# A change to a kernel

A Trainium2 kernel in raw Bass. Each change is traced through the code before it is run; then its result is given, and at the end why.

## The inputs

From the reference program:

~~~python
D_MODEL = 1024
BATCH = 1
SEQ = 256
DEPTH = 2
DEC_BATCH = 8
DEC_SEQ = 4
PAST_LEN = 2048
PAGE_SIZE = 128
RET_HEADS = 8
RET_DK = 64
RET_DV = 128
GLA_HEADS = 4
GLA_DK = 128
GLA_DV = 256
GLA_GATE_RANK = 16
GLA_GATE_NORM = 16.0
RWKV_HEADS = 16
RWKV_HD = 64
RWKV_W = RWKV_HEADS * RWKV_HD
RWKV_DECAY_RANK = 64
RWKV_A_RANK = 64
RWKV_GATE_RANK = 128
RWKV_GN_EPS = 64e-5
D_FF = 2816
N_EXPERTS = 8
TOP_K = 2
N_BRANCH = 3
CHUNK = 64
ROPE_BASE = 10000.0
EPS = 1e-6
RET_PROJ = 2 * RET_HEADS * RET_DK + 2 * RET_HEADS * RET_DV
GLA_PROJ = 2 * GLA_HEADS * GLA_DK + 2 * GLA_HEADS * GLA_DV + GLA_GATE_RANK
RWKV_PROJ = 3 * RWKV_W + RWKV_DECAY_RANK + RWKV_A_RANK + RWKV_GATE_RANK
MERGE_COLS = N_BRANCH * D_MODEL
IN_COLS = RET_PROJ + GLA_PROJ + RWKV_PROJ + MERGE_COLS
kernel_name = 'hybrid_retention_rwkv7_gla_decoder_step'
~~~

The reference program's inputs, by name, type and shape:

~~~text
x_prompt: float32 [1, 256, 1024]
x_sample: float32 [8, 4, 1024]
state_ret: float32 [2, 8, 8, 64, 128]
state_gla: float32 [2, 8, 4, 128, 256]
state_rwkv: float32 [2, 8, 16, 64, 64]
state_shift: float32 [2, 8, 3328]
norm_mix: float32 [2, 1024]
norm_ffn: float32 [2, 1024]
w_in: float32 [2, 1024, 12560]
gla_gk_up: float32 [2, 16, 512]
gla_gk_bias: float32 [2, 512]
gla_norm_w: float32 [2, 256]
rwkv_mu: float32 [2, 3328]
rwkv_w0: float32 [2, 1024]
rwkv_w_up: float32 [2, 64, 1024]
rwkv_a0: float32 [2, 1024]
rwkv_a_up: float32 [2, 64, 1024]
rwkv_g_up: float32 [2, 128, 1024]
rwkv_kk_scale: float32 [2, 1024]
rwkv_ka: float32 [2, 1024]
rwkv_rk: float32 [2, 16, 64]
rwkv_ln_w: float32 [2, 1024]
rwkv_ln_b: float32 [2, 1024]
w_branch: float32 [2, 3, 1024, 1024]
w_out: float32 [2, 1024, 1024]
ffn_w1: float32 [1, 1024, 2816]
ffn_w3: float32 [1, 1024, 2816]
ffn_w2: float32 [1, 2816, 1024]
moe_router: float32 [1, 1024, 8]
moe_w1: float32 [1, 8, 1024, 2816]
moe_w3: float32 [1, 8, 1024, 2816]
moe_w2: float32 [1, 8, 2816, 1024]
norm_final: float32 [1024]
~~~

## The kernel

This version passes the check below. Parts that the changes do not touch are left out, as marked.

~~~python
from contextlib import ExitStack, contextmanager
import numpy as np
import concourse.bass as bass
from concourse import mybir
F32 = mybir.dt.float32
U32 = mybir.dt.uint32
U8 = mybir.dt.uint8
ALU = mybir.AluOpType
ACT = mybir.ActivationFunctionType
D = 1024
DEPTH = 2
NP = 256
NB, NT = 8, 4
NS = NB * NT
T = NP + NS
# ... lines 16 to 26 left out
NE = 8
CAP = 88
FIXED = NE - 1
MAXP = 1 + (2 * T - 1) // CAP
NFF = NE + 1
# ... lines 32 to 34 left out
RING = 8
# ... lines 36 to 49 left out
FF_SLABS = UP_SLABS + DOWN_SLABS
# ... lines 51 to 54 left out
GT = NS // 2
UP = NP + GT + CH
LEVELS64 = LEVELS[:-1]
def constants():
# ... lines 59 to 62 left out
    c["ones"] = np.ones((128, 128))
# ... lines 64 to 95 left out
    c["ingroup"] = ((r % NS < GT) & (r % NS // NT == np.arange(NB // 2)[None, :])) * 1.0
    keep = np.ones(T); keep[[0, 128]] = 0; keep[NP::NT] = 0
# ... lines 98 to 101 left out
    c["inseq4"] = ((p[:, None] % NS) // NT == p[:, None] // NS + 4 * np.arange(2)[None, :]) * 1.0
    c["valid"] = np.stack([np.ones(128), np.ones(128), p < NS], 1)
    c["nowhere"] = (c["valid"] - 1) * 1e6
    c["column"] = np.tile(np.arange(float(CAP)), (128, 1))
# ... lines 106 to 118 left out
    rows = np.arange(128) % CH
    sample = (rows[:, None] < GT) & (np.arange(CH)[None, :] < GT)
    first, first_x, second = m[0][rows, :CH], m[0].T[rows, :CH], m[1][rows, :CH]
    m += [x[rows, :CH] for x in m[:len(LEVELS64)]] + [x.T[rows, :CH] for x in m[:len(LEVELS64)]]
    m += [first_x, first_x, first_x & sample, (first & sample)[:, :GT], (second & sample)[:, :GT]]
    row, tok = rows[:, None], np.arange(GT)[None, :]
    same_seq = (row < NS) & (row % NS < GT) & (row % NS // NT == tok // NT) & (row // NS == 0)
    later = (row // NS == 1) & (row % NS < GT) & (row % NS // NT == tok // NT)
    m += [same_seq & (row < tok), same_seq & (row <= tok), later & (row % NS <= tok)]
# ... lines 128 to 140 left out
        sig = Signals(nc, name)
# ... lines 142 to 148 left out
def build(nc, xT_in, w_mix, w_lora, w_rank, w_gkup, vec_in, vecf_in, router_in, w_ff, s_ret, s_gla, s_rw,
# ... lines 150 to 152 left out
    xT = sb("xT", [128, KT, T])
# ... lines 154 to 158 left out
    ring = sb("ring", [128, RING, KT, 128])
# ... lines 160 to 163 left out
    router = sb("router", [128, KT, NE])
    ctl = sb("ctl", [128, MAXP + 1], U32)
# ... lines 166 to 169 left out
    psum = nc.alloc_psum_tensor("psum", [128, 8 * 512], F32)
    bank = [psum[:, 512 * i:512 * i + 512] for i in range(8)]
# ... lines 172 to 174 left out
    ident, ones, headones, eye64 = cst("ident"), cst("ones"), cst("headones"), cst("eye64")
# ... lines 176 to 189 left out
    def settle(eng):
        eng.sem_inc(settled, 1)
# ... lines 192 to 206 left out
    class Between:
        def __init__(self, slabs):
            self.products = self.emit(slabs)
        def emit(self, slabs):
            for wait, s, out, rhs in slabs:
                wait()
                for k in range(KT):
                    mm = nc.tensor.matmul(out, ring[:, s, k, :], rhs[:, k, :], start=(k == 0), stop=(k == KT - 1))
                    if k == KT - 1:
                        mm.then_inc(slab_done, 1)
# ... lines 217 to 221 left out
    SAMPLE = slice(NP, T)
# ... lines 223 to 230 left out
    slab_in = [nc.alloc_semaphore(name=f"slab_in{s}") for s in range(RING)]
    slab_done = nc.alloc_semaphore(name="slab_done")
# ... lines 233 to 241 left out
    def fills_before(layer, s):
        return layer * (fills(len(STREAM), s) + len(range(s, FF_SLABS, RING)))
    def load_group(sp, p, g):
        n = STREAM[p][1]
        for s in range(n):
            sp.wait_ge(slab_done, g * n + (slabs_before(layer, p) - n + s + 1))
            sp.dma_start(ring[:, s], w_mix[layer, g * n + (BASE[p] + s)]).then_inc(slab_in[s], 16)
    def load_first_group(sp, p, start=0):
        before = STREAM[p - 1][1] if p else 0
        for s in range(start, STREAM[p][1]):
            if p:
                sp.wait_ge(slab_done, slabs_before(layer, p) - before + min(s + 1, before))
            sp.dma_start(ring[:, s], w_mix[layer, BASE[p] + s]).then_inc(slab_in[s], 16)
    def load_next_layer(sp):
        for s in range(RING):
            last_use = max(range(s, FF_SLABS, RING))
            sp.wait_ge(slab_done, slabs_before(layer, len(STREAM)) + last_use + 1)
            sp.dma_start(ring[:, s], w_mix[layer + 1, s]).then_inc(slab_in[s], 16)
    def load_rank(sp, layer, i):
        sp.dma_start(wr[:, i % 2, :], w_rank[layer, i]).then_inc(rank_in[i % 2], 16)
    def slab_arrived(pe, p, g, s):
        pe.wait_ge(slab_in[s], (g + (fills_before(layer, s) + fills(p, s) + 1)) * 16)
    def load_ff_slab(sp, e, j, s, done, n=KT):
        sp.wait_ge(slab_done, done)
        sp.dma_start(ring[:, s, 0:n], w_ff[e, j, :, 0:n]).then_inc(slab_in[s], 16)
    def slab_products(pe, s, out, rhs, n=KT, k0=0, last=KT):
        for k in range(n):
            x = rhs[k0 + k] if isinstance(rhs, list) else rhs[:, k0 + k, :]
            mm = nc.tensor.matmul(out, ring[:, s, k, :], x, start=(k0 + k == 0), stop=(k0 + k == last - 1))
        mm.then_inc(slab_done, 1)
    def narrow_products(pe, s, out, rhs, n=KT, k0=0, last=KT):
        for k in range(n):
            for c in range(2):
                mm = nc.tensor.matmul(out[64 * c:64 * c + 64], ring[:, s, k, 64 * c:64 * c + 64], rhs[:, k0 + k, :],
                                      start=(k0 + k == 0), stop=(k0 + k == last - 1))
        mm.then_inc(slab_done, 1)
# ... lines 278 to 284 left out
    def mix_row(dve, sig, n, row, step, mu, out):
# ... lines 286 to 290 left out
        tail = slice(1 + NP, ROW)
# ... lines 292 to 299 left out
    def retention(nc, block, sig, layer, projected):
# ... lines 301 to 303 left out
        qd = w(128 + NS)
# ... lines 305 to 317 left out
        B = bank
# ... lines 319 to 335 left out
        def _(pe):
            pe.wait_ge(projected("bank_free"), 3 * RING)
            with pe.Fori(0, PAIRS) as i:
# ... lines 339 to 349 left out
                for h in range(2):
                    mm = nc.tensor.transpose(B[3][0:NS, 128 * h:128 * h + 128], vst[:, h, SAMPLE], ident)
# ... lines 352 to 356 left out
                nc.tensor.transpose(B[4][0:NS, 256:384], kr[:, SAMPLE], ident).then_inc(sig("kT"), 1)
                for h in range(2):
                    for t in range(2):
                        c = slice(128 * t, 128 * t + 128)
                        nc.tensor.matmul(B[h][:, c], heads_of(kr, h)[:, c],
                                         heads_of(qr, h)[:, c], start=True, stop=True)
                for h in range(2):
                    mm = nc.tensor.matmul(B[h][0:NS, SAMPLE], heads_of(kr, h)[:, SAMPLE],
# ... lines 365 to 377 left out
                for h in range(2):
                    nc.tensor.matmul(B[h][:, 0:128], vtok[:, 0, h, :], att[:, h, 0, :], start=True, stop=True)
                    nc.tensor.matmul(B[h][:, SAMPLE], vtokS[0:NS, h, :], attS[0:NS, h, :], start=True, stop=False)
# ... lines 381 to 401 left out
                for b in range(NB):
                    for h in range(2):
                        mm = nc.tensor.matmul(heads_of(B[3 + b // 4], h)[:, 128 * (b % 4):128 * (b % 4) + 128],
                                              kseq[0:NS, b, 64 * h:64 * h + 64], vtokS[0:NS, h, :],
# ... lines 406 to 410 left out
                for h in range(2):
                    mm = nc.tensor.matmul(B[2 + 3 * h][:, 0:T], ones, osq[:, h, :], start=True, stop=True)
# ... lines 413 to 415 left out
        def _(act):
            grant(act, sig("evac"), by=2)
            with act.Fori(0, PAIRS) as i:
                def evacuate(j):
                    act.wait_ge(slab_done, i * 6 + (slabs_before(layer, S_GLA) + j + 1))
                    settle(act)
# ... lines 422 to 425 left out
                nc.scalar.activation(vst, proj[:, bass.ds(i * 2 + 8, 2), :], ACT.Copy).then_inc(sig("vst"), 1)
                nc.scalar.activation(gate, proj[:, bass.ds(i * 2 + 16, 2), :], ACT.Copy).then_inc(sig("gate"), 1)
# ... lines 428 to 431 left out
                nc.scalar.activation(vtokS[0:NS], B[3][0:NS, 0:256].rearrange("p (h d) -> p h d", h=2),
# ... lines 433 to 451 left out
                nc.scalar.preload_act_table_set("natural_log_exp_and_others")
        @block.vector
        def _(dve):
            grant(dve, sig("y"))
            with dve.Fori(0, PAIRS) as i:
# ... lines 457 to 467 left out
                nc.vector.tensor_tensor(ktok, B[4][:, 0:256].rearrange("p (t h d) -> p t h d", t=2, h=2),
                                        rep(wide(cst("kdecP")[:, bass.ds(i * 2, 2)].unsqueeze(2), 64), 1, 2), ALU.mult)
                nc.vector.tensor_tensor(ktokS[0:NS], B[4][0:NS, 256:384].rearrange("p (h d) -> p h d", h=2),
                                        wide(cst("kdecS")[0:NS, bass.ds(i * 2, 2)].unsqueeze(2), 64),
                                        ALU.mult).then_inc(sig("ktok"), 1)
                dve.wait_ge(sig("scores"), i + 1)
                for h in range(2):
                    nc.vector.tensor_tensor(att[:, h], B[h][:, 0:NP].rearrange("p (t q) -> p t q", t=2),
                                            rep(dmP[:, i * 2 + h, :], 1, 2), ALU.mult)
                    ins = nc.vector.tensor_tensor(attS[0:NS, h, :], B[h][0:NS, SAMPLE], dmS[0:NS, i * 2 + h, :],
# ... lines 478 to 480 left out
                nc.vector.tensor_tensor(kseq[0:NS], rep(ktokS[0:NS].rearrange("p h d -> p (h d)"), 1, NB),
                                        wide(cst("inseq")[0:NS].unsqueeze(2), 128), ALU.mult).then_inc(sig("kseq"), 1)
# ... lines 483 to 497 left out
                nc.vector.tensor_tensor(y_ret[:, bass.ds(i * 2, 2), :], c1, gate,
                                        ALU.mult).then_inc(sig("y"), 1)
    def gated_linear(nc, block, sig, layer, retained):
# ... lines 501 to 513 left out
        B = bank
# ... lines 515 to 527 left out
        def copies(ap):
            return ap.rearrange("p (g t) -> p g t", t=NS)
        @block.sync
        def _(sp):
            def next_slab(i, s):
                if i + 1 < GLA_H:
                    sp.wait_ge(slab_done, i * 6 + (slabs_before(layer, S_RW) + s + 1))
                    sp.dma_start(ring[:, s], w_mix[layer, (i + 1) * 6 + (BASE[S_RW] + s)]).then_inc(slab_in[s], 16)
# ... lines 536 to 557 left out
        def _(pe):
# ... lines 559 to 561 left out
            def scores(i, L):
# ... lines 563 to 571 left out
                for t in range(2):
                    c = slice(128 * t, 128 * t + 128)
                    last = mm(B[L % 2][:, c], kk[:, c], qq[:, c], start=True, stop=True)
                if L == 0 or LEVELS[L - 1] <= 2:
                    last = mm(B[L % 2][0:NS, 256:288], kk[:, SAMPLE], qq[:, SAMPLE], start=True, stop=True)
                last.then_inc(sig("scores"), 1)
            def square_sum(i):
                pe.wait_ge(sig("o"), 2 * i + 2)
                pe.wait_ge(sig("stS"), NB * i + NB)
                for h in range(2):
                    last = mm(B[2][:, 0:T], ones, osq[:, h, :], start=(h == 0), stop=(h == 1))
                last.then_inc(sig("ss"), 1)
            def values_to_tokens(i):
# ... lines 585 to 589 left out
                for h in range(2):
                    for r in range(4):
                        last = mm(B[3][NS * r:NS * r + NS, 128 * h:128 * h + 128], v(i, h)[:, SAMPLE], ident,
# ... lines 593 to 604 left out
            def output(i, h):
                ob, f = B[h], slice(128 * h, 128 * h + 128)
# ... lines 607 to 612 left out
                mm(ob[:, SAMPLE], vtokS[0:NS, f], attS[0:NS, :], start=True, stop=False)
                for b in range(NB):
                    n = slice(NP + NT * b, NP + NT * b + NT)
# ... lines 616 to 620 left out
            def sample_states(i):
                pe.wait_ge(sig("kseq"), i + 1)
                pe.wait_ge(sig("fin"), i + 1)
                for n in range(2):
                    for r in range(4):
                        rows = slice(NS * r, NS * r + NS)
                        last = mm(B[2 + r][:, 256 * n:256 * n + 256], kseq[rows, n, :], vtokS[rows, :],
# ... lines 628 to 650 left out
        def _(act):
# ... lines 652 to 665 left out
            def rw_row(i, j):
                act.wait_ge(slab_done, i * 6 + (slabs_before(layer, S_RW) + j + 1))
# ... lines 668 to 721 left out
        def _(dve):
# ... lines 723 to 751 left out
            def take(i, L):
# ... lines 753 to 755 left out
                if L == 0:
# ... lines 757 to 760 left out
                    tt(attS[0:NS], ps[0:NS, 256:288], ident[0:NS, 0:NS], ALU.mult)
                    tt(att, both, rep(ident, 1, 2), ALU.mult).then_inc(sig("att"), 1)
                else:
                    dve.wait_ge(sig("att"), NL * i + L)
                    mask = level_mask(LEVELS[L - 1])
                    if LEVELS[L - 1] <= 2:
                        pred(attS[0:NS], mask[0:NS, 0:NS], ps[0:NS, 256:288])
# ... lines 768 to 836 left out
    def rwkv(nc, block, sig, layer):
        w = Work()
        r_ = Work(ring[:, 4:8].rearrange("p s k n -> p (s k n)"))
# ... lines 840 to 863 left out
        P1, P2, W, XX, P3, E = bank[0:6]
        LORA_W, LORA_A, LORA_G = P1, P2, P3
        SIDE_BANK = bank[6], bank[7]
# ... lines 867 to 884 left out
        def group(g):
            return slice(NP + GT * g, NP + GT * g + GT)
        def window(g, first=0):
            return slice(NP + GT * g - first, NP + GT * g - first + CH)
# ... lines 889 to 914 left out
        def _(pe):
# ... lines 916 to 954 left out
            def scores_rest(i):
# ... lines 956 to 974 left out
                for h, g in TILES:
                    last = mm(half(BY_HEAD2[h], g)[:, 3 * CH + 3 * GT:4 * CH], half(kt, h)[:, window(g, NS)],
# ... lines 977 to 1184 left out
        def _(act):
# ... lines 1186 to 1197 left out
            def gates(i):
                act.wait_ge(slab_done, i * 4 + (slabs_before(layer, S_SIDE) + 2))
# ... lines 1200 to 1204 left out
                nc.scalar.preload_act_table_set("natural_log_exp_and_others")
# ... lines 1206 to 1228 left out
            def take(i, ps, done, out, in_):
                act.wait_ge(sig(ps), i + 1)
                ac(out, in_, cp).then_inc(sig(done), 1)
# ... lines 1232 to 1284 left out
        def _(dve):
# ... lines 1286 to 1326 left out
            def to_chunk_end(i):
                dve.wait_ge(sig("eend"), i + 1)
                for n, (src, dst) in enumerate(((bt, bh), (kt, kh))):
                    tt(chunks(dst), chunks(src), wide(eend[:, 0:4].unsqueeze(2), CH), ALU.mult)
                    last = tt(bk[:, :, NS * n:NS * n + GT].rearrange("p g (b t) -> p g b t", t=NT),
# ... lines 1332 to 1378 left out
            def side_gate(i):
                dve.wait_ge(slab_done, i * 4 + (slabs_before(layer, S_SIDE) + 3))
                tt(merged[:, i, :], SIDE_BANK[0][:, 0:T], gate[:, 0, :], ALU.mult).then_inc(sig("side_used"), 1)
            def side_add(i):
                dve.wait_ge(slab_done, i * 4 + (slabs_before(layer, S_SIDE) + 4))
# ... lines 1384 to 1433 left out
            then(copy(Pk[:, :, NS:NS + GT], rep(eye64[:, 0:GT], 1, 2)), "padded", 2)
# ... lines 1435 to 1488 left out
    def arrived(pe, s, g):
        pe.wait_ge(slab_in[s], (fills_before(layer, s) + fills(len(STREAM), s) + 1 + g) * 16)
    def mix_out(nc, block, sig, layer, delta):
# ... lines 1492 to 1495 left out
        SUM, OUT, DOWN, LG = bank[7], bank[4:7], bank[4:6], bank[0]
# ... lines 1497 to 1499 left out
        def _(sp):
            load_group(sp, S_RW_OUT, 1)
            load_first_group(sp, S_OUT)
            if dense:
                for j in range(FF_SLABS):
                    load_ff_slab(sp, 0, j, j % RING, FF0 + j - RING + 1, slab_width(j))
# ... lines 1506 to 1511 left out
            else:
                for j in range(RING):
                    load_ff_slab(sp, 1, j, j, FF0 + j - RING + 1)
        @block.tensor
        def _(pe):
            def logits(k):
# ... lines 1518 to 1520 left out
                last = nc.tensor.matmul(LG[0:NE, 0:T], router[:, k, :], xT[:, k, :], start=(k == 0), stop=(k == KT - 1))
                if k == KT - 1:
                    last.then_inc(sig("logits"), 1)
            for n in range(2 * RING):
                m = n // 2
                slab_arrived(pe, S_RW_OUT, n // RING, n % RING)
# ... lines 1527 to 1529 left out
                for k in range(KT):
                    if n == 1:
                        pe.wait_ge(delta("y"), k + 1)
                    mm = nc.tensor.matmul(bank[n % 4][:, 0:T], ring[:, n % RING, k, :], x[k], start=(k == 0),
                                          stop=(k == KT - 1))
                mm.then_inc(slab_done, 1)
            for s in range(RING):
# ... lines 1537 to 1539 left out
                for k in range(KT):
                    if s == 0:
                        pe.wait_ge(sig("merged"), k + 1)
                    mm = nc.tensor.matmul(OUT[s % 3][:, 0:T], ring[:, s, k, :], merged[:, k, :],
                                          start=(k == 0), stop=(k == KT - 1))
                mm.then_inc(slab_done, 1)
# ... lines 1546 to 1548 left out
            nc.tensor.matmul(SUM[:, 0:T], ones, sqacc, start=True, stop=False)
# ... lines 1550 to 1552 left out
            nc.tensor.matmul(SUM[:, 0:T], ones, sq[:, 1, :], start=False, stop=True).then_inc(sig("sum"), 1)
# ... lines 1554 to 1556 left out
            if dense:
                for n in range(UP_SLABS):
                    f = n // 2
                    arrived(pe, n % RING, n // RING)
                    if f >= 2:
                        pe.wait_ge(sig("product" if n % 2 else "silu"), f - 1)
                    for k in range(KT):
                        if n == 0:
                            pe.wait_ge(sig("normed"), k + 1)
                        mm = nc.tensor.matmul(bank[n % 4][:, 0:T], ring[:, n % RING, k, :], hT[:, k, :],
                                              start=(k == 0), stop=(k == KT - 1))
                    mm.then_inc(slab_done, 1)
                for m in range(KT):
                    if m >= 2:
                        pe.wait_ge(sig("mixed"), KT + m - 1)
                    for c in range(3):
# ... lines 1573 to 1575 left out
                        arrived(pe, j % RING, j // RING)
                        slab_products(pe, j % RING, DOWN[m % 2][:, 0:T], hid, n=6 if c == 2 else KT, k0=KT * c, last=FT)
        @block.scalar
        def _(act):
            ac = nc.scalar.activation
            def square(n):
# ... lines 1582 to 1584 left out
                ac(sq[:, n % 2, :], xT[:, n % KT, :], ACT.Square).then_inc(sig("square"), 1)
            for m in range(KT):
                act.wait_ge(slab_done, slabs_before(layer, S_RW_OUT) + 2 * m + 1)
                if m >= 2:
                    act.wait_ge(sig("part"), m - 1)
                ac(gate[:, m % 2, :], bank[2 * m % 4][:, 0:T], ACT.Sigmoid).then_inc(sig("gate"), 1)
            nc.scalar.preload_act_table_set("natural_log_exp_and_others")
# ... lines 1592 to 1597 left out
            if dense:
                for f in range(FT):
                    act.wait_ge(slab_done, FF0 + 2 * f + 1)
                    if f >= 2:
                        act.wait_ge(sig("product"), f - 1)
                    ac(act1[:, f % 2, :], bank[2 * f % 4][:, 0:T], ACT.Silu).then_inc(sig("silu"), 1)
# ... lines 1604 to 1606 left out
        def _(dve):
            tt, stt = nc.vector.tensor_tensor, nc.vector.scalar_tensor_tensor
            def add_slab(n, src):
                tt(xT[:, n % KT, :], xT[:, n % KT, :], src, ALU.add).then_inc(sig("mixed"), 1)
# ... lines 1611 to 1617 left out
            if not dense:
                tt(router[:, :, :], router[:, :, :], wide(vec[:, V_FFN:V_FFN + KT].unsqueeze(2), NE),
                   ALU.mult).then_inc(sig("router"), 1)
            for m in range(KT):
                n = 2 * m + 1
                dve.wait_ge(slab_done, slabs_before(layer, S_RW_OUT) + n + 1)
                dve.wait_ge(sig("gate"), m + 1)
                tt(part[:, m % 2, :], bank[n % 4][:, 0:T], gate[:, m % 2, :], ALU.mult).then_inc(sig("part"), 1)
                dve.wait_ge(sig("part"), m + 1)
                tt(merged[:, m, :], merged[:, m, :], part[:, m % 2, :], ALU.add).then_inc(sig("merged"), 1)
            for s in range(RING):
                dve.wait_ge(slab_done, slabs_before(layer, S_OUT) + s + 1)
# ... lines 1630 to 1632 left out
            if dense:
                dve.wait_ge(sig("rs"), 1)
                for k in range(KT):
                    stt(out=hT[:, k, :], in0=xT[:, k, :], scalar=vec[:, V_FFN + k:V_FFN + k + 1], in1=rs, op0=ALU.mult,
                        op1=ALU.mult).then_inc(sig("normed"), 1)
                for f in range(FT):
                    n = 2 * f + 1
                    dve.wait_ge(slab_done, FF0 + n + 1)
                    dve.wait_ge(sig("silu"), f + 1)
                    tt(hid[:, f, :], bank[n % 4][:, 0:T], act1[:, f % 2, :], ALU.mult).then_inc(sig("product"), 1)
                for m in range(KT):
                    dve.wait_ge(slab_done, FF0 + UP_SLABS + 3 * m + 3)
# ... lines 1645 to 1649 left out
    def experts(nc, block, sig, layer, merge, rs):
        w = Work()
        w.at = 8 * T
        htok, htok2 = w(2, D), w(2, 128)
        slot, base, gate2, weight = w(2, 3), w(2, 3), w(2, 3), w(3)
        lgn = w(T)
        lg, best, pick8 = w(3, NE), w(3, NE), w(3, NE).bitcast(U32)
        idx, hot, member, place_of, over = w(3, NE), w(2, 3, NE), w(3, NE), w(3, NE), w(3, NE)
        placed, more_of, extra = w(2, 3, NE), w(2, 3, NE), w(2, 3)
        ex, den = w(3), w(3)
        total, npass, more, end, first = w(NE), w(NE), w(NE), w(NE), w(NE)
        before, ctlf = w(MAXP, NE), w(MAXP + 1)
        pick = w(2, 3, CAP)
        gather, gated = w(3, CAP), w(3, CAP)
        scatter = w(T)
        hg, hid = w(KT, CAP), w(FT, CAP)
        act1, oT, otok = w(2, CAP), w(2, CAP), w(2, 128)
        lnv = w(T)
        sq = hid.rearrange("p f c -> p (f c)")[:, 0:4 * T].rearrange("p (n t) -> p n t", n=4)
        down_ring = proj[:, :, :].rearrange("p n t -> p (n t)")[:, 0:6 * D].rearrange("p (s k n) -> p s k n", s=6, k=KT)
        DRING = 6
        down_in = [sig(f"down_in{s}") for s in range(DRING)]
# ... lines 1672 to 1677 stand in the diff
            return eng.value_load(ctl[0:1, MAXP:MAXP + 1], min_val=1, max_val=MAXP)
        def count(p, per, k):
            i, done = p
            return i * per + (done * per + k)
        def column_of(v, n):
            return wide(v.unsqueeze(2), n)
        @block.sync
        def _(sp):
            def freed_up(p, n):
                if n >= RING:
                    return count(p, FF_SLABS, FF0 + n - RING + 1)
                return count(p, FF_SLABS, FF0 - FF_SLABS + max(range(n, UP_SLABS, RING)) + 1)
            def load_up(p, e, n):
                load_ff_slab(sp, e, n, n % RING, freed_up(p, n))
            def load_down(p, e, d):
                if d >= DRING:
                    sp.wait_ge(slab_done, count(p, FF_SLABS, FF0 + UP_SLABS + d - DRING + 1))
                else:
                    sp.wait_ge(slab_done, count(p, FF_SLABS, FF0 - DRING + d + 1))
                n = slab_width(UP_SLABS + d)
                sp.dma_start(down_ring[:, d % DRING, 0:n], w_ff[e, UP_SLABS + d, :, 0:n]).then_inc(down_in[d % DRING], 16)
            for q in range(FIXED):
                p = 0, q
                for d in range(DRING):
# ... lines 1702 to 1723 stand in the diff
                sp.wait_ge(sig("normed"), k + 2)
                sp.dma_start(yT_out[:, k:k + 2, :], hT[:, k:k + 2, :]).then_inc(sig("stored"), 16)
            sp.wait_ge(sig("stored"), 4 * 16)
        @block.tensor
        def _(pe):
            mm = nc.tensor.matmul
            def logits_to_tokens():
                pe.wait_ge(sig("lgn"), 1)
                for i in range(2):
                    nc.tensor.transpose(LT[:, NE * i:NE * i + NE], lgn[0:NE, 128 * i:128 * i + 128], ident[0:NE, 0:NE])
                for r in range(4):
                    mm(LT[NS * r:NS * r + NS, 2 * NE:3 * NE], lgn[0:NE, SAMPLE], ident[0:NE, 0:NE], start=True, stop=True)
                for i in range(2):
                    mm(LT[:, NE * (3 + i):NE * (4 + i)], rs[0:1, 128 * i:128 * i + 128], ones[0:1, 0:NE], start=True,
                       stop=True)
                for r in range(4):
                    last = mm(LT[NS * r:NS * r + NS, 5 * NE:6 * NE], rs[0:1, SAMPLE], ones[0:1, 0:NE], start=True,
                              stop=True)
                last.then_inc(sig("lt"), 1)
            def tokens(i):
                for k in range(KT):
                    last = nc.tensor.transpose(bank[2 + 2 * i + k // 4][:, 128 * (k % 4):128 * (k % 4) + 128],
                                               xT[:, k, 128 * i:128 * i + 128], ident)
                last.then_inc(sig("htok_ps"), 1)
            def sample_tokens():
                for k in range(KT):
                    r = k % 4
                    last = mm(bank[6][NS * r:NS * r + NS, 128 * (k // 4):128 * (k // 4) + 128], xT[:, k, SAMPLE], ident,
                              start=True, stop=True)
                last.then_inc(sig("htok_ps"), 1)
            def ranks():
                pe.wait_ge(sig("member"), 1)
                for i in range(3):
                    o = RANK[:, NE * i:NE * i + NE]
                    for j in range(i):
                        mm(o, ones, member[:, j, :], start=(j == 0), stop=False)
                    if i < 2:
                        mm(o, cst("strict"), member[:, i, :], start=(i == 0), stop=True)
                for r in range(4):
                    mm(RANK[NS * r:NS * r + NS, 2 * NE:3 * NE], cst("strict")[0:NS, 0:NS], member[0:NS, 2, :], start=False,
                       stop=True)
                for j in range(3):
# ... lines 1766 to 1786 stand in the diff
                per = len(range(s, UP_SLABS, RING))
                fill = fills_before(layer, s) + fills(len(STREAM), s) + done * per + n // RING + 1
                pe.wait_ge(slab_in[s], turn * 16 + (i * (per * 16) + fill * 16))
                pe.wait_ge(sig("w3_free" if n % 2 else "w1_free"), turn * (RING // 2) + count(p, FT, n // 2 + 1))
                if n in (2, 3):
                    pe.wait_ge(sig("oT"), count(p, KT, n - 1))
                narrow_products(pe, s, bank[n % 4][:, 0:CAP], hg)
            def scatter_matrix(p):
                pe.wait_ge(sig("gated"), count(p, 1, 1))
                pe.wait_ge(sig("w3_free"), count(p, FT, FT + 1))
                for i, (a, n) in enumerate(TILES):
                    last = nc.tensor.transpose(SC[0:CAP, a:a + n], gated[0:n, i, :], ident[0:n, 0:n])
                last.then_inc(sig("scatter_ps"), 1)
            def down(p, t, m):
                i, done = p
                pe.wait_ge(sig("oT"), t * 2 + count(p, KT, m + 1))
                for c in range(3):
                    d = 3 * m + c
                    pe.wait_ge(down_in[d], t * 16 + (i * 64 + (done * 64 + 16)))
                    n = 6 if c == 2 else KT
                    for k in range(n):
                        for h in range(2):
                            last = mm(DOWN[m][64 * h:64 * h + 64, 0:CAP], down_ring[:, d, k, 64 * h:64 * h + 64],
                                      hid[:, KT * c + k, :], start=(KT * c + k == 0), stop=(KT * c + k == FT - 1))
                    last.then_inc(slab_done, 1)
            def add_up(p, t, m):
                if m == 0:
                    pe.wait_ge(sig("hg"), count(p, 1, 2))
                pe.wait_ge(sig("otok"), t * 2 + count(p, KT, m + 1))
                pe.wait_ge(sig("added"), t * 2 + count(p, KT, m + 1))
                mm(ADD[:, 0:T], otok[0:CAP, m % 2, :], scatter[0:CAP, :], start=True, stop=True).then_inc(sig("sc_ps"), 1)
            def to_tokens(p, t, m):
                pe.wait_ge(sig("oT"), t * 2 + count(p, KT, m + 2))
                nc.tensor.transpose(OTOK[0:CAP, 0:128], oT[:, (m + 1) % 2, :], ident).then_inc(sig("otok_ps"), 1)
            def expert(p):
                pe.wait_ge(sig("hg"), count(p, 1, 1))
                settle(pe)
                with pe.Fori(0, UP_SLABS // RING) as g:
                    for n in range(RING):
                        up(p, n, g)
                for n in range(UP_SLABS // RING * RING, UP_SLABS):
                    up(p, n, 0)
                scatter_matrix(p)
                pe.wait_ge(sig("otok"), count(p, KT, 1))
                pe.wait_ge(sig("added"), count(p, KT, 1))
                gather_tokens(count(p, 1, 2))
                pe.wait_ge(sig("w3_free"), count(p, FT, FT + 2))
                settle(pe)
                with pe.Fori(0, KT // 2) as t:
                    for m in range(2):
                        down(p, t, m)
                        add_up(p, t, m)
                        to_tokens(p, t, m)
            def square_sum(k):
                pe.wait_ge(sig("square"), k + 1)
                last = mm(SUM[:, 0:T], ones, sq[:, k % 4, :], start=(k == 0), stop=(k == KT - 1))
                last.then_inc(sig("summed"), 1)
            logits_to_tokens()
            for i in range(2):
# ... lines 1846 to 1854 stand in the diff
            with pe.Fori(0, rest) as i:
                expert((i, FIXED))
            LAST = rest * KT + FIXED * KT
            pe.wait_ge(sig("otok"), LAST + 1)
            pe.wait_ge(sig("added"), LAST + 1)
            mm(ADD[:, 0:T], otok[0:CAP, 0, :], scatter[0:CAP, :], start=True, stop=True).then_inc(sig("sc_ps"), 1)
            pe.wait_ge(sig("oT"), LAST + 2)
            nc.tensor.transpose(OTOK[0:CAP, 0:128], oT[:, 1, :], ident).then_inc(sig("otok_ps"), 1)
            for k in range(3):
                square_sum(k)
            pe.wait_ge(sig("otok"), LAST + 2)
            pe.wait_ge(sig("added"), LAST + 2)
            mm(ADD[:, 0:T], otok[0:CAP, 1, :], scatter[0:CAP, :], start=True, stop=True).then_inc(sig("sc_ps"), 1)
            for k in range(3, KT):
                square_sum(k)
        @block.scalar
        def _(act):
            ac, cp = nc.scalar.activation, ACT.Copy
            def silu(p, f):
                act.wait_ge(slab_done, count(p, FF_SLABS, FF0 + 2 * f + 1))
                if f == 0:
                    settle(act)
                act.wait_ge(sig("w3_free"), count(p, FT, f + 1))
                ac(act1[:, f % 2, :], bank[2 * f % 4][:, 0:CAP], ACT.Silu).then_inc(sig("w1_free"), 1)
            def take_down(p, m):
# ... lines 1880 to 1886 stand in the diff
                act.wait_ge(sig("otok_ps"), count(p, KT, m + 1))
                ac(otok[0:CAP, (m + 1) % 2, :], OTOK[0:CAP, 0:128], cp).then_inc(sig("otok"), 1)
            def expert(p):
                for f in range(FT):
                    silu(p, f)
                nc.scalar.preload_act_table_set("natural_log_exp_and_others")
                for m in range(KT):
                    take_down(p, m)
                    if m == 1:
                        take_scatter(p)
                    take_tokens(p, m)
            def square(k):
                if k >= 4:
                    act.wait_ge(sig("summed"), k - 3)
                ac(sq[:, k % 4, :], xT[:, k, :], ACT.Square).then_inc(sig("square"), 1)
            grant(act, sig("w1_free"), sig("oT"), by=2)
            grant(act, sig("otok"))
            for i in range(2):
                act.wait_ge(sig("htok_ps"), i + 1)
                for b in range(2):
                    ac(htok[:, i, 512 * b:512 * b + 512], bank[2 + 2 * i + b], cp)
# ... lines 1908 to 1913 stand in the diff
                expert((i, 0))
            rest = passes(act)
            with act.Fori(0, rest) as i:
                expert((i, FIXED))
            LAST = rest * KT + FIXED * KT
            act.wait_ge(sig("added"), LAST + 1)
            settle(act)
            for k in range(2):
                square(k)
            act.wait_ge(sig("otok_ps"), LAST + 1)
            ac(otok[0:CAP, 1, :], OTOK[0:CAP, 0:128], cp).then_inc(sig("otok"), 1)
            for k in range(2, KT):
                if k >= KT - 2:
                    act.wait_ge(sig("added"), LAST + (k - KT + 4))
                square(k)
            act.wait_ge(sig("summed"), KT)
            ac(lnv, SUM[:, 0:T], ACT.Ln, scale=1.0 / D, bias=eps).then_inc(sig("lnv"), 1)
            act.wait_ge(sig("lnv"), 1)
            ac(lgn, lnv, ACT.Exp, scale=-0.5).then_inc(sig("rs"), 1)
        @block.vector
        def _(dve):
            tt, ts, stt = nc.vector.tensor_tensor, nc.vector.tensor_scalar, nc.vector.scalar_tensor_tensor
            copy, reduce = nc.vector.tensor_copy, nc.vector.tensor_reduce
# ... lines 1937 to 1943 left out
            def equal():
                return tt(pick.rearrange("p c i n -> p (c i) n"), rep(cst("column"), 1, 6), column_of(flat(slot), CAP),
# ... lines 1946 to 1948 left out
            tt(lgn[0:NE], LG[0:NE, 0:T], rs[0:NE], ALU.mult).then_inc(sig("lgn"), 1)
            dve.wait_ge(sig("lt"), 1)
            then(copy(lg, LT[:, 0:3 * NE].rearrange("p (i e) -> p i e", i=3)))
# ... lines 1952 to 1956 left out
            tt(ex, best[:, :, 1], best[:, :, 0], ALU.subtract).then_inc(sig("dif"), 1)
            dve.wait_ge(sig("dif"), 1)
            then(copy(idx, pick8))
            choice = idx[:, :, 0:2].rearrange("p i c -> p c i")
            for c in range(2):
                last = tt(hot[:, c], rep(cst("iota8"), 1, 3), column_of(idx[:, :, c], NE), ALU.is_equal)
            then(last)
            tt(member, hot[:, 0], hot[:, 1], ALU.add).then_inc(sig("member"), 1)
            ts(base, choice, float(CAP), None, ALU.mult)
            copy(weight, LT[:, 3 * NE:6 * NE:NE])
            dve.wait_ge(sig("rank"), 1)
            then(ts(over, RANK[:, 0:3 * NE].rearrange("p (i e) -> p i e", i=3), float(CAP), 1e6, ALU.is_ge, ALU.mult))
            then(tt(place_of, over, RANK[:, 0:3 * NE].rearrange("p (i e) -> p i e", i=3), ALU.add))
            for c in range(2):
                last = tt(placed[:, c], hot[:, c], place_of, ALU.mult)
            then(last)
            then(reduce(flat(slot), placed.rearrange("p c i e -> p (c i) e"), mybir.AxisListType.X, ALU.add))
            then(tt(slot, slot, base, ALU.add))
            copy(total, RANK[:, 3 * NE:4 * NE])
            then(equal())
            then(tt(gather, pick[:, 0], pick[:, 1], ALU.add))
            tt(gather, gather, column_of(weight, CAP), ALU.mult).then_inc(sig("picked"), 1)
# ... lines 1979 to 1991 stand in the diff
            tt(gate2[:, 1, :], gate2[:, 0, :], ex, ALU.mult)
            then(ts(npass, total, float(CAP), None, ALU.is_gt))
            for c in range(2, -(-T // CAP)):
                then(ts(more, total, float(CAP * c), None, ALU.is_gt))
                then(tt(npass, npass, more, ALU.add))
            then(nc.vector.tensor_tensor_scan(end, cst("ones")[:, 0:NE], npass, 0.0, ALU.mult, ALU.add))
            then(tt(first, end, npass, ALU.subtract))
            then(stt(out=first, in0=first, scalar=float(NE - 1), in1=cst("iota8"), op0=ALU.add, op1=ALU.subtract))
            then(ts(first, first, float(CAP), -1e6, ALU.mult, ALU.add))
            then(ts(over, over, 1e-6, 0.5, ALU.mult, ALU.is_gt))
            then(tt(over, over, rep(first, 1, 3), ALU.mult))
            for c in range(2):
                last = tt(more_of[:, c], hot[:, c], over, ALU.mult)
            then(last)
            then(reduce(flat(extra), more_of.rearrange("p c i e -> p (c i) e"), mybir.AxisListType.X, ALU.add))
            then(tt(slot, slot, extra, ALU.add))
            then(tt(before, rep(end, 1, MAXP), wide(cst("passno").unsqueeze(2), NE), ALU.is_le))
            then(reduce(ctlf[:, 0:MAXP], before, mybir.AxisListType.X, ALU.add))
            then(ts(ctlf[:, 0:MAXP], ctlf[:, 0:MAXP], 1.0, float(NE), ALU.add, ALU.min))
            then(ts(ctlf[:, MAXP:], end[:, NE - 1:], 1.0, None, ALU.add))
            copy(ctl[:, :], ctlf).then_inc(sig("ctl"), 1)
            def choose(p, f):
                if f == 2:
                    equal().then_inc(sig("pick"), 1)
                elif f == 3:
                    dve.wait_ge(sig("pick"), count(p, 5, 1))
                    tt(pick.rearrange("p c i n -> p (c i) n"), pick.rearrange("p c i n -> p (c i) n"),
                       column_of(flat(gate2), CAP), ALU.mult).then_inc(sig("pick"), 1)
                elif f == 4:
                    dve.wait_ge(sig("pick"), count(p, 5, 2))
                    dve.wait_ge(sig("scatter_ps"), count(p, 1, 1))
                    tt(gated, pick[:, 0], pick[:, 1], ALU.add).then_inc(sig("gated"), 1)
                elif f == 5:
                    ts(slot, slot, float(-CAP), None, ALU.add).then_inc(sig("pick"), 1)
                elif f == 6:
                    dve.wait_ge(sig("pick"), count(p, 5, 3))
# ... lines 2028 to 2034 stand in the diff
                    tt(gather, gather, column_of(weight, CAP), ALU.mult).then_inc(sig("picked"), 1)
            def add_up(p, m):
                dve.wait_ge(sig("sc_ps"), count(p, KT, m + 1))
                k = (m - 2) % KT
                tt(xT[:, k, :], xT[:, k, :], ADD[:, 0:T], ALU.add).then_inc(sig("added"), 1)
            def expert(p):
                for f in range(FT):
                    dve.wait_ge(slab_done, count(p, FF_SLABS, FF0 + 2 * f + 2))
                    if f == 0:
                        settle(dve)
                    dve.wait_ge(sig("w1_free"), count(p, FT, f + 3))
# ... lines 2046 to 2053 stand in the diff
            grant(dve, sig("added"), sig("scatter_ps"))
            with dve.Fori(0, FIXED) as i:
                expert((i, 0))
            rest = passes(dve)
            with dve.Fori(0, rest) as i:
                expert((i, FIXED))
            LAST = rest * KT + FIXED * KT
            for m in range(2):
                dve.wait_ge(sig("sc_ps"), LAST + (m + 1))
                settle(dve)
                tt(xT[:, KT - 2 + m, :], xT[:, KT - 2 + m, :], ADD[:, 0:T], ALU.add).then_inc(sig("added"), 1)
            dve.wait_ge(sig("rs"), 1)
            for k in range(KT):
                stt(out=hT[:, k, :], in0=xT[:, k, :], scalar=vecf[:, k:k + 1], in1=lgn, op0=ALU.mult,
                    op1=ALU.mult).then_inc(sig("normed"), 1)
    def project_in(nc, block, sig, layer):
        kept = Kept()
        w = Work()
        w.at = kept.end
        lnv, rs = w(T), w(T)
        z, neg, la = w(4, T), w(4, T), w(4, T)
        gk = w(T)
        row, step = w(2, ROW), w(2, ROW)
        sq = w(2, T)
        SUM, GK, LORA = bank[7], bank[4], bank[5:7]
        Z = bank[4:8]
        first = layer == 0
        @block.sync
        def _(sp):
            if first:
                sp.dma_start(table[:, 0:FRONT], table_in[:, 0:FRONT]).then_inc(sig("front"), 16)
                for k in range(0, KT, 2):
                    sp.dma_start(xT[:, k:k + 2, :], xT_in[:, k:k + 2, :]).then_inc(sig(f"x{k}"), 16)
# ... lines 2087 to 2102 left out
        def _(pe):
# ... lines 2104 to 2107 left out
            mm(SUM[:, 0:T], ones, sqacc, start=True, stop=True).then_inc(sig("sum"), 1)
# ... lines 2109 to 2119 left out
            for n in range(3 * RING):
                slab_arrived(pe, S_RET, n // RING, n % RING)
                if n >= 4:
                    pe.wait_ge(sig("bank_free"), n - 3)
                slab_products(pe, n % RING, bank[n % 4][:, 0:T], hT)
# ... lines 2125 to 2133 left out
        def _(act):
            ac, cp = nc.scalar.activation, ACT.Copy
            def evacuate(n, func=cp):
                act.wait_ge(slab_done, slabs_before(layer, S_RET) + n + 1)
                ac(proj[:, n, :], bank[n % 4][:, 0:T], func).then_inc(sig("bank_free"), 1)
            nc.scalar.preload_act_table_set("natural_log_exp_and_others")
            if first:
                for k in range(KT):
# ... lines 2142 to 2144 left out
                    ac(sq[:, k % 2, :], xT[:, k, :], ACT.Square).then_inc(sig("square"), 1)
# ... lines 2146 to 2169 left out
            for n in range(5, 2 * RING):
# ... lines 2171 to 2174 left out
            for n in range(2 * RING, 3 * RING):
                evacuate(n, ACT.Silu)
            nc.scalar.preload_act_table_set("natural_log_exp_and_others")
        @block.vector
        def _(dve):
# ... lines 2180 to 2198 left out
            for k in range(KT):
                stt(out=hT[:, k, :], in0=xT[:, k, :], scalar=vec[:, V_MIX + k:V_MIX + k + 1], in1=rs, op0=ALU.mult,
# ... lines 2201 to 2231 left out
def kernel(**inputs):
# ... lines 2233 to 2250 left out
        orders = range(24), [n for i in range(GLA_H) for n in slabs_of_head(i)], [n for g in RW_ORDER for n in g]
# ... lines 2252 to 2265 left out
    w_ff = np.zeros((NFF, FF_SLABS, 128, KT, 128), np.float32)
# ... lines 2267 to 2269 left out
    for e in range(NFF):
        w_ff[e, 0:UP_SLABS:2] = slabs(w1[e])
        w_ff[e, 1:UP_SLABS:2] = slabs(w3[e])
        s2 = slabs(w2[e])
        for c in range(3):
            n = 6 if c == 2 else 8
            w_ff[e, UP_SLABS + c::3, :, 0:n] = s2[:, :, 8 * c:8 * c + n]
# ... lines 2277 to 2280 left out
    toks = np.concatenate([a["x_prompt"][0], a["x_sample"].reshape(NS, D)])
    arrays = {
        "xT": toks.T.reshape(KT, 128, T).transpose(1, 0, 2),
        "w_mix": w_mix, "w_lora": w_lora, "w_rank": w_rank, "w_gkup": a["gla_gk_up"], "vec": vec,
        "vecf": feat(a["norm_final"]), "router": a["moe_router"][0].reshape(KT, 128, NE).transpose(1, 0, 2),
        "w_ff": w_ff,
# ... lines 2287 to 2316 left out
~~~

## The check

Each version is built for the chip and then run in the instruction-level simulator with its race detector on. The run must end, and the outputs must be finite and agree with the reference within bounds. A version can fail by a data race, a semaphore race, a deadlock, NaN or inf, wrong values, a read of memory that it has not written, or a refusal by the build. The simulator fills memory that was never written with NaN and refuses most reads of bytes that still belong to an earlier tile.

## Change 1, to the kernel above

~~~diff
--- before.py
+++ after.py
@@ -1672,6 +1672,7 @@
         LG, LT, RANK = bank[0], bank[1], bank[0][:, 0:4 * NE]
         HG, SC, DOWN, OTOK, ADD, SUM = bank[4:8], bank[1], bank[2:4], bank[6], bank[7], bank[0]
         FF0 = slabs_before(layer, len(STREAM))
+        FREED = 4, 5, 6, 7, 0, 1, 2, 3
         TILES = ((0, 128), (128, 128), (256, 32))
         def passes(eng):
             eng.wait_ge(sig("ctl"), 1)
@@ -1702,22 +1703,22 @@
                     load_down(p, q + 1, d)
                 for n in range(RING, UP_SLABS):
                     load_up(p, q + 1, n)
-                ahead = (4, 5, 6, 7, 0, 1, 2, 3) if q + 1 < FIXED else ()
-                for n in ahead[0:4]:
+                for n in FREED:
                     load_up((0, q + 1), q + 2, n)
                 for d in range(DRING, DOWN_SLABS):
                     load_down(p, q + 1, d)
-                    for n in ahead[d - 2:d - 1]:
-                        load_up((0, q + 1), q + 2, n)
             with sp.Fori(0, passes(sp)) as i:
                 e = sp.value_load(ctl[0:1, bass.ds(i, 1)], min_val=0, max_val=NE)
+                following = sp.value_load(ctl[0:1, bass.ds(i + 1, 1)], min_val=0, max_val=NE)
                 p = i, FIXED
-                for n in range(RING):
-                    load_up(p, e, n)
                 for d in range(DRING):
                     load_down(p, e, d)
                 for n in range(RING, UP_SLABS):
                     load_up(p, e, n)
+                for n in FREED:
+                    sp.wait_ge(slab_done, freed_up((i, FIXED + 1), n))
+                    settle(sp)
+                    sp.dma_start(ring[:, n], w_ff[following, n]).then_inc(slab_in[n], 16)
                 for d in range(DRING, DOWN_SLABS):
                     load_down(p, e, d)
             for k in range(0, KT, 2):
@@ -1766,21 +1767,24 @@
                     n = TILES[j][1]
                     last = mm(RANK[:, 3 * NE:4 * NE], ones[0:n], member[0:n, j, :], start=(j == 0), stop=(j == 2))
                 last.then_inc(sig("rank"), 1)
+            def keep_busy(n, unused):
+                for k in range(n):
+                    mm(unused[:, 0:T], ones, xT[:, k, :], start=True, stop=True)
             def gather_tokens(n):
                 pe.wait_ge(sig("picked"), n)
                 for j in range(2):
                     for r in range(4):
+                        rows = slice(NS * r, NS * r + NS)
+                        mm(HG[r][:, CAP * j:CAP * j + CAP], htok2[rows, j, :], gather[rows, 2, :], start=(j == 0), stop=False)
+                for r in range(4):
+                    for j in range(2):
                         k = 4 * j + r
                         for i in range(2):
                             for c in range(2):
-                                mm(HG[r][64 * c:64 * c + 64, CAP * j:CAP * j + CAP],
-                                   htok[:, i, 128 * k + 64 * c:128 * k + 64 * c + 64], gather[:, i, :],
-                                   start=(i == 0), stop=False)
-                    for r in range(4):
-                        rows = slice(NS * r, NS * r + NS)
-                        last = mm(HG[r][:, CAP * j:CAP * j + CAP], htok2[rows, j, :], gather[rows, 2, :], start=False,
-                                  stop=True)
-                last.then_inc(sig("hg_ps"), 1)
+                                last = mm(HG[r][64 * c:64 * c + 64, CAP * j:CAP * j + CAP],
+                                          htok[:, i, 128 * k + 64 * c:128 * k + 64 * c + 64], gather[:, i, :],
+                                          start=False, stop=(j == 1 and i == 1))
+                    last.then_inc(sig("hg_ps"), 1)
             def up(p, n, turn):
                 i, done = p
                 s = n % RING
@@ -1846,9 +1850,11 @@
                 tokens(i)
             ranks()
             sample_tokens()
+            keep_busy(5, bank[7])
             pe.wait_ge(sig("htok"), 1)
             gather_tokens(1)
             pe.wait_ge(sig("zeroed"), 1)
+            keep_busy(1, bank[3])
             with pe.Fori(0, FIXED) as i:
                 expert((i, 0))
             rest = passes(pe)
@@ -1880,7 +1886,7 @@
                 act.wait_ge(slab_done, count(p, FF_SLABS, FF0 + UP_SLABS + 3 * m + 3))
                 ac(oT[:, m % 2, :], DOWN[m % 2][:, 0:CAP], cp).then_inc(sig("oT"), 1)
             def take_scatter(p):
-                act.wait_ge(sig("scatter_ps"), count(p, 1, 1))
+                act.wait_ge(sig("scatter_ps"), count(p, 1, 2))
                 act.wait_ge(sig("sc_ps"), count(p, KT, 2))
                 ac(scatter[0:CAP, :], SC[0:CAP, 0:T], cp)
             def take_tokens(p, m):
@@ -1908,6 +1914,7 @@
                 if i == 0:
                     act.wait_ge(sig("dif"), 1)
                     ac(ex, ex, ACT.Exp).then_inc(sig("exp"), 1)
+            nc.scalar.preload_act_table_set("silu_and_others")
             act.wait_ge(sig("htok_ps"), 3)
             ac(htok2, bank[6][:, 0:256].rearrange("p (j n) -> p j n", j=2), cp).then_inc(sig("htok"), 1)
             with act.Fori(0, FIXED) as i:
@@ -1979,13 +1986,13 @@
             nc.vector.memset(oT[:, 1, :], 0.0)
             nc.vector.memset(otok[:, 0, :], 0.0)
             nc.vector.memset(scatter, 0.0).then_inc(sig("zeroed"), 1)
-            dve.wait_ge(sig("hg_ps"), 1)
-            def take_gathered():
+            def take_gathered(done):
                 for r in range(4):
+                    dve.wait_ge(sig("hg_ps"), done + (r + 1))
                     last = tt(hg[:, r::4, :], HG[r][:, 0:2 * CAP].rearrange("p (j n) -> p j n", j=2),
                               column_of(vec[:, V_FFN + r:V_FFN + KT:4], CAP), ALU.mult)
                 last.then_inc(sig("hg"), 1)
-            take_gathered()
+            take_gathered(0)
             dve.wait_ge(sig("exp"), 1)
             then(ts(den, ex, 1.0, None, ALU.add))
             then(nc.vector.reciprocal(gate2[:, 0, :], den))
@@ -2028,7 +2035,7 @@
                     equal().then_inc(sig("pick"), 1)
                 elif f == 7:
                     dve.wait_ge(sig("pick"), count(p, 5, 4))
-                    dve.wait_ge(sig("hg_ps"), count(p, 1, 1))
+                    dve.wait_ge(sig("hg_ps"), count(p, 4, 4))
                     tt(gather, pick[:, 0], pick[:, 1], ALU.add).then_inc(sig("pick"), 1)
                 elif f == 8:
                     dve.wait_ge(sig("pick"), count(p, 5, 5))
@@ -2046,8 +2053,7 @@
                     tt(hid[:, f, :], bank[(2 * f + 1) % 4][:, 0:CAP], act1[:, f % 2, :],
                        ALU.mult).then_inc(sig("w3_free"), 1)
                     choose(p, f)
-                dve.wait_ge(sig("hg_ps"), count(p, 1, 2))
-                take_gathered()
+                take_gathered(count(p, 4, 4))
                 for m in range(KT):
                     add_up(p, m)
             grant(dve, sig("w3_free"), by=2)
~~~

### Trace

1. The hunks in order.
   - `FREED`: a tuple of ring slots.
   - SP: all eight next-expert up slabs now load before downs 6 to 23, also at q=6. The dynamic loop prefetches its next pass using `following`. Touched: `ring`, `slab_in`, `slab_done`, `ctl`, `settled`.
   - PE: `keep_busy` is new. `gather_tokens` puts the `htok2` products first and makes four `hg_ps` increments (banks 4 to 7).
   - PE calls: five products into `bank[7]`, one into `bank[3]`.
   - ACT: the `scatter_ps` threshold rises by one; a table preload is added.
   - DVE: `take_gathered(done)` waits per bank, and the f==7 threshold becomes `count(p, 4, 4)`.

2. Constants. `FT` is 22 (2816/128), so `UP_SLABS`=44, `DOWN_SLABS`=24 (three for each of 8 m) and `FF_SLABS`=68. `freed_up(p, n)` for n<8 asks for `max(range(n, UP_SLABS, RING))+1` slabs of the preceding pass: n=4 needs 37, n=7 needs 40, n=0 needs 41, n=3 needs 44. The order in `FREED` is therefore ascending in threshold.

3. Can moving these loads ahead of downs 6 to 23 block SP for ever? At q=0 the largest new wait is FF0+44, which needs only the up products of pass 0. Their slabs 8 to 43 and downs 0 to 5 are issued earlier in the same trip. Down 6 needs FF0+44+1, a larger value. PE reaches down 0 with slot 0 already filled, so `slab_done` moves to 45 and down 6 loads. The middle trip q=3 adds 3·68 throughout. No cycle arises.

4. At q=6 the new call is `load_up((0, 7), 8, n)`. Is slab set 8 what the first dynamic pass needs? `NFF` is 9, so index 8 exists. In the routing, `base` is choice·CAP, so expert index 7, stored as slab set 8, has its first CAP slots in pass 7, which is i=0. The `passno` constant is left out, but the slot arithmetic only works if `ctl[0]` is 8: an overflow of expert e moves to place+(7+start)·CAP, with place at least CAP, so it begins at i=1+start. The hard-coded 8 agrees.

5. Dynamic prefetch threshold: `freed_up((i, FIXED + 1), n)` is i·68 + 8·68 + FF0 − 68 + max + 1 = FF0 + (7+i)·68 + max + 1. Pass 7+i begins at FF0+(7+i)·68, so this is the last use of slot n in the current pass. For i=0, n=4: FF0+476+37. The slot is free when it is overwritten, and its earlier fill was consumed, so two DMAs never share one `slab_in` in flight.

6. Fill counts in PE: `per` is 6 for s<4 and 5 otherwise; the wait adds i·per·16 and done·per·16. The sequence of fills in each slot is unchanged: the first fill of pass 7+i is still the first of that pass, only issued sooner. Before i=0 the fills of q=6 supply it; before i=1 the trip i=0 does. Nothing is loaded twice, since the `for n in range(RING): load_up(p, e, n)` loop is removed.

7. `following` reads `ctl[0:1, i+1]`. `ctl` has `MAXP + 1` = 8 columns, MAXP = 1 + 575//88 = 7. The largest i is 6, giving column 7, which holds the pass count, 1 to 7. Otherwise a column holds at most 8 through `ALU.min`. Both lie within 0 to 8 and within `w_ff`. All columns are written by `copy(ctl[:, :], ctlf)`, awaited in `passes(sp)`. Columns beyond the real passes only select unused slabs.

8. The last trip prefetches slabs that nobody consumes. Could the write damage anything? It waits for the last reader of each slot, the experts' block is in the final layer, and the tail uses `sq` (in `hid`), `xT`, `hT` and `down_ring` (in `proj`), not `ring`. `slab_in` gets increments without a later wait; no printed line clears or waits on it afterwards. How the end of the program treats an unawaited DMA is not shown. `settle(sp)` increments `settled`; no printed line reads it.

9. `gather_tokens` accumulation. For r=0: j=0 writes bank 4, all 128 output partitions, columns 0 to 87 with `start=True`. The Trainium skill's PSUM page says this clears the written bits over the bank in those quadrants. Then j=1 writes columns 88 to 175 with `start=False` on clear bits, which overwrites. The `htok` products follow with `start=False` on set bits and add. No second start occurs, so neither half is lost. `stop` only falls at j=1; the same page says that flag has no effect of its own.

10. Index check: `htok2` partition group r, column j holds k=4j+r, as `sample_tokens` wrote it. `HG[r]` columns j receive k=4j+r, and `hg[:, r::4]` reads them as such. The 32-row products go to four different banks in turn, and each repeat in one bank uses the same row tile. Each 128-row product needs every row group and follows in program order.

11. `hg_ps`: the first gather gives 1 to 4, matched by `take_gathered(0)`. Pass 0 gives 5 to 8, matched by `count(p, 4, 4)`+r+1 with p=(0,0). At i=6: 28+r+1. At (0,7): 32+r+1, after eight gathers (32). f==7 wants 4 before overwriting `gather`: exactly the earlier gather finished.

12. Can DVE overwrite `hg` early, as it now starts after bank 4 alone? The up products precede the gather on PE, and the Trainium skill's TensorE page says matmuls complete in program order. DVE reads bank 4 while PE writes 5, 6 and 7: different banks. PE touches bank 7 (`ADD`) or 6 (`OTOK`) again only after `hg` reaches `count(p, 1, 2)`, incremented after r=3.

13. `keep_busy(5, bank[7])`: the prior user is `SUM`, read by ACT for `rs`. DVE forms `lgn` from `rs`, and PE waited `lgn` in `logits_to_tokens`, so that read is past. `tokens` uses banks 2 to 5 and `sample_tokens` bank 6; bank 7 has no reader until `HG[3]`, restarted with `start=True`. The output is 288 columns, inside 512. `xT` was read by `tokens` already, and its next write follows `sc_ps`.

14. `keep_busy(1, bank[3])`: ACT read bank 3 into `htok` before the `htok` increment, which PE waited for. Next in bank 3 is up slab n=3 with a start, on the same queue. No DVE reader is open.

15. `take_scatter` waits `count(p, 1, 2)`. `grant(dve, sig("added"), sig("scatter_ps"))` gives one, PE's first `scatter_matrix` makes two, and that transpose precedes the downs on PE. The new value is reachable and names this pass's transposes; DVE's `count(p, 1, 1)` still admits `gated` for the first pass.

16. The preload of `silu_and_others` follows the last Exp of this stretch; the `htok2` copy after it is a filler function held in every set. The exact set name is not listed by the Trainium skill; a Silu set must exist because Silu runs already.

17. Nothing met fails. The riskiest new access is the prefetch into `ring` inside the dynamic loop, closed by `sp.wait_ge(slab_done, freed_up((i, FIXED + 1), n))`. Residual doubt lies in the unawaited last prefetch and the table name. The forecast is a pass.

Verdict before the run: it passes the check (chance of passing: 83 in 100).

### Result

The version passed the check.

## Why change 1 passed

A near version failed with a data race:

~~~text
PsumBankConflict: PSUM bank conflict (core 0): PE WRITE(psum) and the earlier Activation READ(psum) both use PSUM bank 3, partitions 0-31, and nothing orders them: the earlier instruction is Activation instruction #1326 and engine PE is only synchronized with Activation instructions through #1324.
Prior Instruction I-19269 : ACT Activation out=[dt.float32@work_set+2816:[[16032, 128], [1, 512]]] in=[dt.float32@psum_set+1536:[[4096, 128], [1, 512]], 0, 1, 0] func=ActivationFunctionType.Copy 
[cut]
~~~

From that version to this one (the hunks that bear on the fault; 4 others are left out):

~~~diff
--- before.py
+++ after.py
@@ -1766,7 +1768,7 @@
                     last = mm(RANK[:, 3 * NE:4 * NE], ones[0:n], member[0:n, j, :], start=(j == 0), stop=(j == 2))
                 last.then_inc(sig("rank"), 1)
-            def keep_busy(n):
+            def keep_busy(n, unused):
                 for k in range(n):
-                    mm(bank[3][:, 0:T], ones, xT[:, k, :], start=True, stop=True)
+                    mm(unused[:, 0:T], ones, xT[:, k, :], start=True, stop=True)
             def gather_tokens(n):
                 pe.wait_ge(sig("picked"), n)
@@ -1849,9 +1851,9 @@
             ranks()
             sample_tokens()
-            keep_busy(5)
+            keep_busy(5, bank[7])
             pe.wait_ge(sig("htok"), 1)
             gather_tokens(1)
             pe.wait_ge(sig("zeroed"), 1)
-            keep_busy(1)
+            keep_busy(1, bank[3])
             with pe.Fori(0, FIXED) as i:
                 expert((i, 0))
~~~

The easiest place to break is the pair of warming calls on PE. `tokens(0)` fills banks 2 and 3, and ACT empties them with `ac(htok[:, i, 512 * b:512 * b + 512], bank[2 + 2 * i + b], cp)`; i=0, b=1 is bank 3. PE learns that these reads are over only at `pe.wait_ge(sig("htok"), 1)`, since the sole printed `htok` increment sits on the later `htok2` copy.

The near version called `keep_busy(5)` above that wait, and its helper always wrote `bank[3]`. The message names that pair: the ACT input `psum_set+1536` is 3·512, bank 3, and the output `work_set+2816` is 8·288 + 512, the second half of `htok[:, 0]`. ACT's #1326 was not covered by PE's synchronization through #1324.

Here the five early products go to `bank[7]`. Its next use is `HG[3]`, on the same PE queue, opened with `start=(j == 0)`. Of the warming calls only `keep_busy(1, bank[3])` still writes bank 3, and it stands below the `htok` wait. In the kernel before the change no warming products existed, so the wait stood before PE's next bank-3 write.

The deciding rule, that two engines must be ordered on one PSUM bank and quadrant, is in the message and on the Trainium skill's PSUM page.

On a chip. No chip run of this version is shown, and a pass in the simulator leaves that open.

The trace in hindsight. The forecast was right. Steps 13 and 14 decided it: bank 7 before the `htok` wait, bank 3 after it. The counts recompute: 37 to 44 for the freed slots, FF0+476+37, columns up to 7, `hg_ps` 4, 8 and 32.

Step 13 rests partly on left-out lines for how ACT reads `SUM` and how DVE waits for `rs`; step 4 infers `ctl[0]` without the `passno` constant; step 8 leaves `settled` open. The pass settles for the checker the unconsumed last prefetch and the set name `silu_and_others`. The near version's run shows that the bank choice, ranked below the `ring` prefetch, was the live risk.

To carry over. When filler matmuls are added to keep PE busy, check for their scratch bank which engine last read it, and whether PE has already waited for that read at the exact place of the call.
